# A change to a kernel

A Trainium2 kernel in Tile. Each change is traced through the code before it is run; then its result is given, and at the end why.

## The inputs

From the reference program:

~~~python
D_MODEL = 1024
BATCH = 1
SEQ = 256
DEPTH = 2
GRID_W = 64
CTX_LEN = 256
N_MIXERS = 2
NA_HEADS = 16
NA_HEAD_DIM = D_MODEL // NA_HEADS
NA_WIN_R = 8
NA_WIN_C = 16
NA_QCOLS = 16
NA_KCOLS = NA_QCOLS + NA_WIN_C
DIFF_HEADS = 8
DIFF_HEAD_DIM = 64
DIFF_V_DIM = 2 * DIFF_HEAD_DIM
Q_BLOCK = 128
ROPE_THETA = 10000.0
ROPE_AXIS_DIM = DIFF_HEAD_DIM // 2
D_FF = 2816
N_EXPERTS = 8
TOP_K = 2
D_FF_EXPERT = 3584
NORM_EPS = 1e-6
kernel_name = "hybrid_natten_diffattn_moe_dit"
_drawn_inputs = setup_inputs
def setup_inputs(seed: int = 0) -> dict:
    key = jax.random.key(seed)
    ks = iter(jax.random.split(key, 40))
    D = D_MODEL
    def nrm(shape, scale):
        return jax.random.normal(next(ks), shape, jnp.float32) * scale
    def gain(n):
        return 1.0 + nrm((n,), 0.01)
    inp = {}
    inp["x"] = nrm((BATCH, SEQ, D), 1.0)
    inp["c"] = nrm((BATCH, D), 1.0)
    inp["ctx"] = nrm((BATCH, CTX_LEN, D), 1.0)
    inp["c_ctx"] = nrm((D,), 1.0)
    inp["l0_w_ada"] = nrm((D, 6 * D), 0.5 * D ** -0.5)
    inp["l0_b_ada"] = nrm((6 * D,), 0.02)
    inp["l0_norm_mix"] = gain(D)
    inp["l0_w_qkv"] = nrm((D, 3 * D), D ** -0.5)
    inp["l0_rpb"] = nrm((NA_HEADS, 2 * NA_WIN_R - 1, 2 * NA_WIN_C - 1), 0.1)
    inp["l0_w_o"] = nrm((D, D), D ** -0.5)
    inp["l0_norm_ffn"] = gain(D)
    inp["l0_w_gate"] = nrm((D, D_FF), D ** -0.5)
    inp["l0_w_up"] = nrm((D, D_FF), D ** -0.5)
    inp["l0_w_down"] = nrm((D_FF, D), D_FF ** -0.5)
    inp["l1_w_ada"] = nrm((D, 6 * D), 0.5 * D ** -0.5)
    inp["l1_b_ada"] = nrm((6 * D,), 0.02)
    inp["l1_norm_mix"] = gain(D)
    inp["l1_w_qkv"] = nrm((D, 3 * D), D ** -0.5)
    inp["l1_lambda_q1"] = nrm((DIFF_HEAD_DIM,), 0.1)
    inp["l1_lambda_k1"] = nrm((DIFF_HEAD_DIM,), 0.1)
    inp["l1_lambda_q2"] = nrm((DIFF_HEAD_DIM,), 0.1)
    inp["l1_lambda_k2"] = nrm((DIFF_HEAD_DIM,), 0.1)
    inp["l1_subln"] = gain(DIFF_V_DIM)
    inp["l1_w_o"] = nrm((D, D), D ** -0.5)
    inp["l1_norm_ffn"] = gain(D)
    inp["l1_w_router"] = nrm((D, N_EXPERTS), D ** -0.5)
    inp["l1_w_gate"] = nrm((N_EXPERTS, D, D_FF_EXPERT), D ** -0.5)
    inp["l1_w_up"] = nrm((N_EXPERTS, D, D_FF_EXPERT), D ** -0.5)
    inp["l1_w_down"] = nrm((N_EXPERTS, D_FF_EXPERT, D), D_FF_EXPERT ** -0.5)
    inp["final_norm"] = gain(D)
    return inp
def setup_inputs(seed=0):
    import zlib
    import numpy as np
    out = dict(_drawn_inputs(seed))
    spreads = {}
    factors = {'l0_norm_mix': 8.0,
     'l0_rpb': 8.0,
     'l0_norm_ffn': 8.0,
     'l1_norm_mix': 8.0,
     'l1_lambda_q2': 5.729,
     'l1_lambda_k2': 3.778,
     'l1_subln': 64.0,
     'l1_norm_ffn': 8.0,
     'final_norm': 33.892,
     'l1_lambda_q1': 6.784,
     'l1_lambda_k1': 5.22}
    for name, (base, spread) in spreads.items():
        noise = np.random.default_rng([zlib.crc32(name.encode()), seed]).standard_normal(out[name].shape)
        drawn = base * np.exp(spread * noise) if base else spread * noise
        out[name] = __import__('jax').numpy.asarray(drawn.astype(out[name].dtype))
    for name, factor in factors.items():
        out[name] = (out[name] * factor).astype(out[name].dtype)
    return out
~~~

## The kernel

This version passes the check below. Parts that the changes do not touch are left out, as marked.

~~~python
import math
from contextlib import ExitStack
from itertools import islice
import numpy as np
import concourse.bass as bass
import concourse.tile as tile
from concourse import mybir
F32 = mybir.dt.float32
F32R = mybir.dt.float32r
I32 = mybir.dt.int32
U32 = mybir.dt.uint32
AF = mybir.ActivationFunctionType
OP = mybir.AluOpType
AX = mybir.AxisListType
D = 1024
S = 256
C = 256
T = S + C
KC = D // 128
GRID_W = 64
WIN_R, WIN_C = 8, 16
NH0 = 16
NH1 = 8
FF = 2816
NFF = FF // 128
HALF = NFF // 2
# ... lines 27 to 33 stand in the diff
ADN = (0, 1, 2, 3, 4, 5, 7)
DPULL = 3
AGU = (1,)
LAM_INIT = 0.8 - 0.6 * math.exp(-0.3 * 1)
NEG = -1.0e30
def _cols(v):
    return np.ascontiguousarray(np.asarray(v).reshape(-1, 128).T)
def _consts():
    f = np.float32
    ident = np.eye(128, dtype=f)
    upper = np.triu(np.ones((128, 128), f), 1)
    iota = np.broadcast_to(np.arange(128, dtype=f), (128, 128))
    iota8 = np.broadcast_to(np.arange(8, dtype=f), (128, 8))
    return np.concatenate([ident, upper, iota, iota8], axis=1)
def _rope():
    f = np.float32
    pos = np.arange(S)
    inv = (f(10000.0) ** (-np.arange(0, 32, 2, dtype=f) / f(32))).astype(f)
    cs, sn = np.zeros((128, S), f), np.zeros((128, S), f)
    for p in range(128):
        d = p % 64
        x = (pos // GRID_W if d < 32 else pos % GRID_W).astype(f)
        a = (x * inv[d % 16]).astype(f)
        cs[p] = np.cos(a)
        sn[p] = np.sin(a) * (-1.0 if d % 32 < 16 else 1.0)
    return np.concatenate([cs, sn], axis=1)
CO = {"ident": (0, 128), "upper": (128, 256), "iota": (256, 384), "iota8": (384, 392)}
def _bias_index():
    q = np.arange(S)
    r, c = q // GRID_W, q % GRID_W
    dr = r[None, :] - r[:, None] + WIN_R - 1
    ws = np.clip(c - WIN_C // 2, 0, GRID_W - WIN_C)
    ok = (c[None, :] >= ws[:, None]) & (c[None, :] < ws[:, None] + WIN_C)
    dc = np.where(ok, c[None, :] - c[:, None] + WIN_C - 1, 2 * WIN_C - 1)
    return dr, dc
def prep(inp):
    g = {k: np.asarray(v) for k, v in inp.items()}
    a = {}
    xt = np.concatenate([g["x"][0], g["ctx"][0]], axis=0).T
    a["xT"] = np.ascontiguousarray(xt.reshape(KC, 128, 2, S).transpose(1, 2, 0, 3))
    a["consts"] = _consts()
    a["rope"] = _rope()
    cond = np.stack([g["c"][0], g["c_ctx"]], axis=-1)
    parts = [cond.reshape(KC, 128, 2).transpose(1, 0, 2).reshape(128, 16)]
    parts += [_cols(g["l0_b_ada"]), _cols(g["l1_b_ada"])]
    parts += [_cols(g[n]) for n in ("l0_norm_mix", "l0_norm_ffn", "l1_norm_mix", "l1_norm_ffn")]
    parts += [g["l1_subln"].reshape(128, 1)]
    parts += [g["l1_w_router"].reshape(KC, 128, NE).transpose(1, 0, 2).reshape(128, KC * NE)]
    lam = np.concatenate([g["l1_lambda_q1"], g["l1_lambda_k1"], g["l1_lambda_q2"], g["l1_lambda_k2"]])
    a["lam"] = lam.reshape(1, 256)
    a["small"] = np.concatenate(parts, axis=1)
    a["rows"] = np.stack([g["final_norm"], g["l1_b_ada"][5 * D:]], axis=0)
    rpb = np.pad(g["l0_rpb"], ((0, 0), (0, 0), (0, 1)), constant_values=NEG)
    dr, dc = _bias_index()
    b = rpb[:, dr, dc]
    a["bias"] = np.ascontiguousarray(b.reshape(NH0, 2, 128, S))
    for i in (0, 1):
        w = g[f"l{i}_w_ada"].reshape(KC, 128, 3, UNIT)
        if i == 0:
            w0 = w[:, :, 0].reshape(2, 4, 128, 2, 4, 256)
            a["ada00"] = np.ascontiguousarray(w0.transpose(4, 0, 2, 1, 3, 5).reshape(4, 2, 128, UNIT))
        w = w.reshape(4, 2, 128, 3, 2, 1024)
        a[f"ada{i}"] = np.ascontiguousarray(w.transpose(3, 4, 0, 2, 1, 5).reshape(3, 8, 128, UNIT)[1 - i:])
        w = g[f"l{i}_w_qkv"].reshape(KC, 128, 3, 4, 2, 128)
        qk = w[:, :, :2].transpose(3, 4, 1, 2, 0, 5).reshape(4, 2, 128, UNIT)
        v = w[:, :, 2].transpose(2, 1, 0, 3, 4).reshape(4, 1, 128, UNIT)
        a[f"qkv{i}"] = np.ascontiguousarray(np.concatenate([qk, v], axis=1))
        w = g[f"l{i}_w_o"].reshape(2, 4, 128, 2, 4, 128)
        a[f"wo{i}"] = np.ascontiguousarray(w.transpose(0, 3, 2, 4, 1, 5).reshape(2, 2, 128, UNIT))
# ... lines 103 to 107 left out
    w = gu[..., :3072].reshape(2, NE, 4, 2, 128, 3, 4, 256)
    a["egu"] = np.ascontiguousarray(w.transpose(1, 5, 2, 4, 3, 6, 0, 7).reshape(NE, 12, 128, 2 * UNIT))
    w = gu[..., 3072:].reshape(2, NE, 2, 4, 128, 4, 128)
    a["eboth"] = np.ascontiguousarray(w.transpose(1, 2, 4, 3, 5, 0, 6).reshape(NE, 2, 128, 2 * UNIT))
    w = g["l1_w_down"].reshape(NE, 7, 4, 128, D)
    a["edown"] = np.ascontiguousarray(w.transpose(0, 1, 3, 2, 4).reshape(NE, 7, 128, 2 * UNIT))
# ... lines 114 to 122 left out
        self.on, self.work = False, []
# ... lines 124 to 136 left out
class Stream:
# ... lines 138 to 145 left out
    def order(self, units):
        self.units = units
        self.index = {u[0]: i for i, u in enumerate(units)}
    def ring(self, name, *pools):
        self.rings[name] = [p for p in pools for _ in range(p[1])]
# ... lines 151 to 154 left out
    def pair(self, name):
        ring = self.rings[name]
        i = self.count[name] % len(ring)
        if ring[i] is None:
# ... lines 159 to 172 left out
    def load_to(self, n):
        while self.loaded < min(n, len(self.units)):
            key, ap, cols, _, name = self.units[self.loaded]
            if callable(ap):
                ap = ap()
            if name not in self.rings or ap is None:
                return
            if cols > UNIT:
                t = self.pair(name)
                if t is None:
# ... lines 183 to 192 left out
    def piece(self, n):
        while self.split < min(n, len(self.units)):
# ... lines 195 to 204 left out
            c = slice(o, min(o + PIECE, cols))
            n_ = c.stop - o
# ... lines 207 to 210 left out
            self.nc.scalar.copy(h[:, :n_], r[:, c])
            later(lambda: self.nc.vector.tensor_sub(l[:, :n_], r[:, c], h[:, :n_].bitcast(F32)))
# ... lines 213 to 231 left out
    def unit(self, key, ahead=None):
        i = self.index[key]
        self.split_to(i + 1 + (self.ahead if ahead is None else ahead))
# ... lines 235 to 240 left out
def body(tc, A, out):
    nc = tc.nc
    V, SC, PE, GP = nc.vector, nc.scalar, nc.tensor, nc.gpsimd
# ... lines 244 to 303 left out
    steps = [(e, j) for e in range(NE) for j in range(4)]
# ... lines 305 to 320 left out
    units += expert_units(ORDER[0])
    def mm3(o, sH, sL, mH, mL, start, stop):
        PE.matmul(o, sH, mH, start=start, stop=False)
        PE.matmul(o, sH, mL, start=False, stop=False)
        PE.matmul(o, sL, mH, start=False, stop=stop)
    with ExitStack() as top:
        cp = top.enter_context(tc.tile_pool(name="consts", bufs=1))
# ... lines 328 to 338 left out
        ident = cst("ident")
        ones = cp.tile([128, 128], F32, name="ones")
        GP.memset(ones, 1.0)
        sil = cp.tile([128, KC, 32], F32, name="sil")
        GP.memset(sil, 0.0)
# ... lines 344 to 349 left out
        def ada_out(l, s, lo, n, src):
# ... lines 351 to 354 left out
            if s != 1 and lo <= c < lo + n:
                gn = sm(("nm" if s == 0 else "nf") + str(l))
                for v in range(2):
                    V.scalar_tensor_tensor(scal[:, l, s // 2, v], mod[:, l, s, v, c:c + 8], 1.0, gn,
                                           op0=OP.add, op1=OP.mult)
        def ada_acc(l, s, k, acc):
            w = st.raw_unit(("ada", l, s, k))
            for i in range(2):
                wk = w[:, 1024 * i:1024 * i + 1024]
                for v in range(2):
                    x = sil[:, 2 * (k % 4) + i, v:v + 1]
                    if k % 4 == 0 and i == 0:
                        V.tensor_scalar(acc[v], wk, x, None, op0=OP.mult)
                    else:
                        V.scalar_tensor_tensor(acc[v], wk, x, acc[v], op0=OP.mult, op1=OP.add)
                yield
        def ada_mm(l, s, h, psp, tag):
            p = psp.tile(None, None, tag)
            for k in range(KC):
                w = st.raw_unit(("ada", l, s, 4 * h + k // 2))
                for j in range(4):
                    PE.matmul(p[32 * j:32 * j + 32, :256], sil[:, k, :],
                              w[:, 1024 * (k % 2) + 256 * j:1024 * (k % 2) + 256 * j + 256],
                              start=(k == 0), stop=(k == KC - 1), tile_position=(0, 32 * j),
# ... lines 379 to 381 left out
            SC.copy(adas[:, :256], p[:, :256])
            yield
            p = psp.tile(None, None, tag)
            for q in range(2):
                PE.transpose(p[:, 128 * q:128 * q + 128], adas[:, 128 * q:128 * q + 128], ident)
# ... lines 387 to 389 left out
        def ada_sum(acc, psp, tag):
            p = psp.tile(None, None, tag)
            for v in range(2):
                for j in range(4):
                    PE.matmul(p[32 * j:32 * j + 32, 256 * v:256 * v + 256], ones[:, :32],
                              acc[v][:, 256 * j:256 * j + 256], start=True, stop=True,
                              tile_position=(0, 32 * j), skip_group_check=True)
            SC.copy(adas, p)
        def ada_end(l, s, h, psp, tag):
            p = psp.tile(None, None, tag)
            for q in range(4):
                PE.transpose(p[:, 128 * q:128 * q + 128], adas[:, 128 * q:128 * q + 128], ident)
# ... lines 402 to 404 left out
            if (l, s, h) == (1, 2, 1):
                for j in range(0, 4, 2):
                    p = psp.tile(None, None, tag)
                    for i in range(2):
                        PE.matmul(p[:, 256 * i:256 * i + 256],
                                  ident[:, 32 * (j + i):32 * (j + i) + 1].to_broadcast([128, 128]), adas[:, :256],
                                  start=True, stop=True)
                    c = slice(256 * j, 256 * j + 512)
                    V.tensor_add(g2r[:, c], p, g2r[:, c])
# ... lines 414 to 423 left out
        def ada00(c, psp):
            p = psp.tile(None, None, "o")
            for h in range(2):
                w = st.raw_unit(("ada00", c, h))
                for k4 in range(4):
                    k = 4 * h + k4
                    for j in range(4):
                        PE.matmul(p[32 * j:32 * j + 32, :128], sil[:, k, :],
                                  w[:, 512 * k4 + 128 * j:512 * k4 + 128 * j + 128],
                                  start=(k == 0), stop=(k == KC - 1), tile_position=(0, 32 * j),
                                  skip_group_check=True)
            t = misc.tile([128, 128], F32, name="adas0", bufs=1)
            SC.copy(t, p[:, :128])
            p = psp.tile(None, None, "pt")
            PE.transpose(p[:, :128], t, ident)
            src = p[:, :128].rearrange("r (t c x) -> r x t c", t=2, c=2, x=32)
            b = sm("b0")[:, 0:16].rearrange("r (t c) -> r t c", t=2)[:, :, 2 * c:2 * c + 2]
            cc = slice(2 * c, 2 * c + 2)
            for v in range(2):
                V.tensor_add(mod[:, 0, 0, v].rearrange("r (t c) -> r t c", t=2)[:, :, cc], src[:, v], b)
                V.scalar_tensor_tensor(scal[:, 0, 0, v, cc], mod[:, 0, 0, v, 8 + 2 * c:10 + 2 * c], 1.0,
                                       sm("nm0")[:, cc], op0=OP.add, op1=OP.mult)
# ... lines 446 to 449 left out
        def rstd(ss, n, dim, eps=None):
# ... lines 451 to 453 left out
            if eps is None:
                V.tensor_scalar(v, ss, 1.0 / dim, EPS, op0=OP.mult, op1=OP.add)
            elif isinstance(eps, list):
                for i in range(n):
                    V.scalar_tensor_tensor(v[:, i:i + 1], ss[:, i:i + 1], 1.0 / dim, eps[i],
                                           op0=OP.mult, op1=OP.add)
            else:
                V.scalar_tensor_tensor(v, ss, 1.0 / dim, eps, op0=OP.mult, op1=OP.add)
            V.tensor_scalar(y, v.bitcast(I32), -0.5, float(0x5F3759DF), op0=OP.mult, op1=OP.add)
            V.tensor_scalar(v, v, -0.5, None, op0=OP.mult)
            yf = y.bitcast(F32)
            for _ in range(3):
                for i in range(n):
                    V.scalar_tensor_tensor(t[:, i:i + 1], yf[:, i:i + 1], v[:, i:i + 1], yf[:, i:i + 1],
                                           op0=OP.mult, op1=OP.mult)
                V.scalar_tensor_tensor(yf, t, 1.5, yf, op0=OP.add, op1=OP.mult)
            return yf
        def row_bcast(r, n, p):
            for i in range(n):
                dg = misc.tile([128, 128], F32, name="dg", bufs=3)
                V.tensor_scalar(dg, ident, r[:, i:i + 1], None, op0=OP.mult)
                last = PE.matmul(p[:, 128 * i:128 * i + 128], ones, dg, start=True, stop=True)
            return last
        def warm(n, tag, after=None):
            with tc.issue_after(after.ins) if after else ExitStack():
                p = PT.tile(None, None, tag)
                for _ in range(n):
                    PE.matmul(p[:, :128], ones, ones, start=True, stop=True)
        class Norm:
# ... lines 483 to 486 left out
            def add(self, res, last):
                q = self.ss if self.first else self.sbp.tile([128, S], F32, name="sq", bufs=4)
                SC.activation(q, res, AF.Square)
                if not self.first:
                    (V if last else GP).tensor_add(self.ss, self.ss, q)
                self.first = False
            def sums(self, p, o):
                for i in range(2):
                    PE.matmul(p[:, o + i:o + i + 1], self.ss[:, 128 * i:128 * i + 128], ones[:, 0:1],
# ... lines 496 to 503 left out
            def chunk(self, l, n, k, res, h32=None, split=True):
# ... lines 505 to 507 left out
                V.scalar_tensor_tensor(t, res, scal[:, l, n, v, k:k + 1], self.rb, op0=OP.mult, op1=OP.mult)
                if h32 is not None:
                    SC.activation(h32, t, AF.Identity, bias=b, scale=1.0)
                if split:
                    c = slice(S * v, S * v + S)
                    SC.activation(hH[:, k, c], t, AF.Identity, bias=b, scale=1.0)
# ... lines 514 to 516 left out
        psp = mid.enter_context(tc.tile_pool(name="ps", bufs=1, space=bass.MemoryType.PSUM))
        class PT:
            bufs = {"mm": 3, "s": 2, "pt": 2, "o": 1}
# ... lines 520 to 522 left out
        lp = top.enter_context(tc.tile_pool(name="late", bufs=1, side="right"))
        resL = lp.tile([128, KC, S], F32, name="resL")
        g2r = lp.tile([128, D], F32, name="g2r")
# ... lines 526 to 537 left out
        with tc.tile_pool(name="x0", bufs=1) as xp:
# ... lines 539 to 545 left out
            with tc.manual_schedule(engines={mybir.EngineType.Activation}):
# ... lines 547 to 560 left out
                def first_mm(c, k):
                    for t in range(2):
                        if (c, t) not in ps1:
                            ps1[c, t] = PT.tile(None, None, "pt" if c and t else "mm")
# ... lines 565 to 581 left out
        def residual(l, n, c, p, v):
            V.scalar_tensor_tensor(rr[v][:, c], p[:, :S], gate(l, n, v)[:, c:c + 1], rr[v][:, c],
                                   op0=OP.mult, op1=OP.add)
        def wo_gen(l, oH, oL, nv):
            for n in range(KC):
                w = st.unit(("wo", l, 0, n // 4), 1 - l)
                p = PT.tile(None, None, "mm")
# ... lines 589 to 595 left out
        def wo_rest(l, oH, oL, v, after):
            nm = Norm(sc_p, v)
            tk = slice(S * v, S * v + S)
            for n in range(KC):
                w = st.unit(("wo", l, 1, n // 4))
                p = PT.tile(None, None, "mm")
# ... lines 602 to 612 left out
        at = ap_.enter_context(tc.tile_pool(name="att", bufs=1))
# ... lines 614 to 616 left out
        def evac_q(i, p, n, scale):
            rows = slice(0, 64), slice(64, 128)
            for b in range(2):
                SC.activation(QH[i][rows[b], b, :n], p[rows[b], :n], AF.Copy, scale=scale)
            for b in range(2):
                SC.activation(QH[i][rows[1 - b], b, :n], p[rows[b], :n], AF.Copy, scale=scale)
            H, L = QH[i], QL[i]
            def low():
                for b in range(2):
                    V.scalar_tensor_tensor(L[rows[b], b, :n], p[rows[b], :n], scale, H[rows[b], b, :n].bitcast(F32),
                                           op0=OP.mult, op1=OP.subtract)
# ... lines 628 to 631 left out
        def evac_k(p, kk, n0, n1):
            rows = slice(0, 64), slice(64, 128)
            for b in range(2):
                SC.copy(kk[rows[b], b, n0:n1], p[rows[b], n0:n1])
            def low():
                for b in range(2):
                    V.tensor_sub(kk[rows[1 - b], b, n0:n1], p[rows[b], n0:n1], kk[rows[b], b, n0:n1].bitcast(F32))
            later(low)
        def evac_v(l, g, half, p):
            tb = slice(2 * half, 2 * half + 2)
# ... lines 642 to 647 left out
            SC.copy(H, src)
# ... lines 649 to 655 left out
        def alloc_qk(pair, nq):
            QH[pair] = at.tile([128, 2, nq], F32R, name=f"QH{nq}", bufs=2)
            QL[pair] = at.tile([128, 2, nq], F32R, name=f"QL{nq}", bufs=2)
            for b in range(2):
                GP.memset(QL[pair][64 * (1 - b):64 * (1 - b) + 64, b].bitcast(F32), 0.0)
            KK[pair] = at.tile([128, 2, T], F32R, name="KK", bufs=2)
        def v_gen(l, g):
            w = st.unit(("qkv", l, g, 2), None if l else 0 if g else 1)
            alloc_v(l, g)
            for half in range(2):
                p = PT.tile(None, None, "mm")
                for i in range(2):
                    tb = 2 * half + i
                    o = p[:, 256 * i:256 * i + 256]
                    for k in range(KC):
                        tk = slice(128 * tb, 128 * tb + 128)
# ... lines 672 to 678 left out
        def qkv0_gen(g):
            yield from v_gen(0, g)
            for c in range(2):
# ... lines 682 to 684 left out
                for t in range(2):
                    w = unit_c(u, t)
                    p = PT.tile(None, None, "mm")
# ... lines 688 to 702 left out
        for _ in v_gen(0, 0):
# ... lines 704 to 715 left out
        def score0(i, qb):
            pair, b = divmod(i, 2)
            p = PT.tile(None, None, "s")
            scores(p, pair, b, slice(128 * qb, 128 * qb + 128), slice(0, T))
# ... lines 720 to 722 left out
            V.tensor_scalar(m[:, 1:2], m[:, 0:1], -1.0, None, op0=OP.mult)
            SC.activation(s, s, AF.Exp, bias=m[:, 1:2], scale=1.0, accum_out=m[:, 2:3])
            soft[i, qb] = (s, m)
        def score0c(i):
            pair, b = divmod(i, 2)
            p = PT.tile(None, None, "s")
            for qb in range(2):
                tk = slice(256 + 128 * qb, 384 + 128 * qb)
                scores(p[:, 256 * qb:256 * qb + 256], pair, b, tk, slice(S, T))
# ... lines 732 to 734 left out
            V.tensor_scalar(mc[:, 2:4], mc[:, 0:2], -1.0, None, op0=OP.mult)
            for qb in range(2):
                SC.activation(ec[:, qb], p[:, 256 * qb:256 * qb + 256], AF.Exp, bias=mc[:, 2 + qb:3 + qb],
                              scale=1.0, accum_out=mc[:, 4 + qb:5 + qb])
            soft[i, 2] = (ec, mc)
        def norm0(i, part):
            if not part:
                for qb in range(2):
                    s, m = soft[i, qb]
                    V.reciprocal(m[:, 3:4], m[:, 2:3])
                    V.tensor_scalar(s, s, m[:, 3:4], None, op0=OP.mult)
# ... lines 746 to 748 left out
            for qb in range(2):
                SC.activation(ec[:, qb], ec[:, qb], AF.Copy, scale=mc[:, 6 + qb:7 + qb])
        ptl = {}
        def turn0(i, hf):
# ... lines 753 to 756 left out
            for kc in range(2):
                for qb in range(2):
                    src = soft[i, 2][0][:, qb] if hf == 2 else soft[i, qb][0][:, 256 * hf:256 * hf + 256]
                    PE.transpose(p[:, kc, 128 * qb:128 * qb + 128], src[:, 128 * kc:128 * kc + 128], ident)
            SC.copy(H, p)
# ... lines 762 to 764 left out
        def value0(i, hf):
# ... lines 766 to 780 left out
            r = slice(64 * b, 64 * b + 64)
            SC.copy(o[r], p[64 * (1 - b):64 * (1 - b) + 64])
            def split():
                SC.copy(oH[r, pair], o[r])
# ... lines 785 to 789 left out
        def pull(gen, n):
            for _ in range(n):
# ... lines 792 to 797 left out
        nc.gpsimd.dma_start(lv[:, :S], A["lam"].to_broadcast([128, 256]))
        for i in range(2):
            V.tensor_tensor_reduce(lv[:, 256:320], lv[:, 128 * i:128 * i + 64], lv[:, 128 * i + 64:128 * i + 128],
                                   1.0, 0.0, OP.mult, OP.add, lamt[:, i:i + 1])
# ... lines 802 to 804 left out
        V.tensor_scalar(lamt[:, 5:6], sm("subln"), 1.0 - LAM_INIT, None, op0=OP.mult)
        load_bias(0)
        adq = chain(*[ada_mm(0, s, h, PT, "mm") for s, h in ((1, 0), (1, 1), (2, 0))])
# ... lines 808 to 834 left out
        with tc.manual_schedule(engines={mybir.EngineType.Activation}):
# ... lines 836 to 844 left out
            for i in range(NH0 + 1):
                done = 0
                for n, _ in enumerate(head0(i)):
                    to = PACE[i] * (n + 1) // 9
                    for _ in range(done, to):
# ... lines 850 to 852 left out
            for _ in range(100):
                step()
            for _ in adq:
# ... lines 856 to 872 left out
        nc.gpsimd.dma_start(g2r, A["rows"][1:2].to_broadcast([128, D]))
        aH, aL = {}, {}
        def glu(f, pg, pu):
# ... lines 876 to 881 left out
            SC.copy(aH[f], a)
# ... lines 883 to 886 left out
        for hf in range(2):
            f0 = 0
            if hf == 0:
                ps = [PT.tile(None, None, "mm" if i < 3 else "pt") for i in range(4)]
                us = [st.unit(("gu", f), 1 - f) for f in range(2)]
                for v in range(2):
                    tk = slice(S * v, S * v + S)
                    for f in range(2):
                        for t in range(2):
                            w = unit_c(us[f], t)
                            for k in range(KC):
                                mm3(ps[2 * f + t][:, tk], *w(k), hH[:, k, tk], hL[:, k, tk],
                                    k == 0, k == KC - 1)
                for f in range(2):
                    glu(f, ps[2 * f], ps[2 * f + 1])
                f0 = 2
            for f in range(f0, HALF):
                u = st.unit(("gu", hf * HALF + f))
                pp = []
                for t in range(2):
                    w = unit_c(u, t)
                    p = PT.tile(None, None, "mm")
# ... lines 909 to 914 left out
            if hf == 0:
                while (0, 2, 1) not in ada_done:
                    next(gen1)
                for c in range(KC):
                    w = st.unit(("dn", 0, 0, c))
                    p = PT.tile(None, None, "mm")
# ... lines 921 to 925 left out
            else:
                pull(gen1, 100)
                gen = iter(())
                for v in range(2):
                    nm = Norm(sc_p, v)
                    tk = slice(S * v, S * v + S)
                    for c in range(KC):
                        w = st.unit(("dn", 1, v, c))
                        p = PT.tile(None, None, "mm")
# ... lines 935 to 951 left out
        at = ap_.enter_context(tc.tile_pool(name="att1", bufs=1))
# ... lines 953 to 956 left out
        def rope(p):
# ... lines 958 to 960 left out
            SC.copy(t1, p[:, :S])
            V.stream_shuffle(sw, t1, shuf)
            V.tensor_mul(t2, p[:, :S], trig[:, :S])
            GP.tensor_mul(sw, sw, trig[:, S:])
            GP.tensor_add(t2, t2, sw)
# ... lines 966 to 973 left out
        def qkv1_gen(g):
            for c in range(2):
# ... lines 976 to 978 left out
                for t in range(2):
                    w = unit_c(u, t)
                    p = PT.tile(None, None, "mm")
# ... lines 982 to 988 left out
        def first_qkv1():
            us = st.unit(("qkv", 1, 0, 0)), st.unit(("qkv", 1, 0, 1), 0)
            tiles = [(c, t) for c in range(2) for t in range(2)]
            ps = {ct: PT.tile(None, None, "mm" if i < 3 else "pt") for i, ct in enumerate(tiles)}
            for v in range(2):
                tk = slice(S * v, S * v + S)
                for c, t in tiles:
                    if t >= v:
                        for k in range(KC):
                            mm3(ps[c, t][:, tk], *unit_c(us[c], t)(k), hH[:, k, tk], hL[:, k, tk],
                                k == 0, k == KC - 1)
            for c in range(2):
                alloc_qk(c, S)
                for t in range(2):
                    qk1(c, ps[c, t], t)
            for _ in v_gen(1, 0):
# ... lines 1005 to 1008 left out
        def stage_a1(i):
            a = {}
            for qb in range(2):
                tk = slice(128 * qb, 128 * qb + 128)
                es, m = [], at.tile([128, 8], F32, name="m8", bufs=4)
                for b in range(2):
                    p = PT.tile(None, None, "s")
                    scores(p, i, b, tk, slice(0, T))
                    V.tensor_reduce(m[:, b:b + 1], p, axis=AX.X, op=OP.max)
                    V.tensor_scalar(m[:, 2 + b:3 + b], m[:, b:b + 1], -0.125, None, op0=OP.mult)
                    e = at.tile([128, T], F32, name="sx1", bufs=5)
                    SC.activation(e, p, AF.Exp, bias=m[:, 2 + b:3 + b], scale=0.125,
# ... lines 1021 to 1024 left out
        def stage_b1(i):
# ... lines 1026 to 1028 left out
            for qb in range(2):
                (e0, e1), m = a[qb]
                V.reciprocal(m[:, 6:7], m[:, 5:6])
                V.scalar_tensor_tensor(m[:, 7:8], m[:, 6:7], lamt[:, 4:5], m[:, 4:5], op0=OP.mult, op1=OP.mult)
                V.scalar_tensor_tensor(e0, e1, m[:, 7:8], e0, op0=OP.mult, op1=OP.add)
                V.scalar_tensor_tensor(m[:, 0:1], m[:, 4:5], EPS, m[:, 4:5], op0=OP.mult, op1=OP.mult)
            for hf in range(2):
                p = PT.tile(None, None, "pt").rearrange("p (k q) -> p k q", k=2)
                for kc in range(2):
                    for qb in range(2):
                        kk = 2 * hf + kc
                        PE.transpose(p[:, kc, 128 * qb:128 * qb + 128],
                                     a[qb][0][0][:, 128 * kk:128 * kk + 128], ident)
                SC.copy(H[:, 2 * hf:2 * hf + 2], p)
# ... lines 1043 to 1047 left out
        def stage_c1(i):
# ... lines 1049 to 1051 left out
            vc = slice(128 * c, 128 * c + 128)
# ... lines 1053 to 1057 left out
            SC.activation(o, p[:, :S], AF.Copy, scale=lamt[:, 5:6])
            ohd[i] = (o, q)
        def stage_d1(i, *fill):
            o, q = ohd.pop(i)
            p = PT.tile(None, None, "o")
            for tb in range(2):
                last = PE.matmul(p[:, 256 + tb:257 + tb], q[:, 128 * tb:128 * tb + 128], ones[:, 0:1],
# ... lines 1065 to 1072 left out
            SC.copy(oH[:, i, :S], o)
            V.tensor_sub(oL[:, i, :S], o, oH[:, i, :S].bitcast(F32))
        wra = op_.tile([128, KC, NE], F32, name="wra")
        rcst = op_.tile([128, NE], F32, name="rcst")
        wr = sm("router").rearrange("p (k e) -> p k e", k=KC)
        V.tensor_mul(wra, wr, scal[:, 1, 1, 0].unsqueeze(2).to_broadcast([128, KC, NE]))
        p = PT.tile(None, None, "o")
        for k in range(KC):
            PE.matmul(p[:, :NE], shift(1, 1, 0)[:, k:k + 1].to_broadcast([128, 128]), wr[:, k],
                      start=(k == 0), stop=(k == KC - 1))
        V.tensor_copy(rcst, p[:, :NE])
# ... lines 1084 to 1107 left out
        def wo_part(n, k0, k1):
            if n not in pw:
                pw[n] = PT.tile(None, None, "s" if n in (3, 4) else "mm")
# ... lines 1111 to 1132 left out
        def turn(n):
# ... lines 1134 to 1136 left out
            for tb in range(2):
                r = resL[:, n, 128 * tb:128 * tb + 128]
                PE.transpose(by_token[tb][:, 128 * c:128 * c + 128], r, ident)
            last = PE.matmul(pr[:NE, :S], wra[:, n], resL[:, n], start=(n == 0), stop=(n == KC - 1))
# ... lines 1141 to 1160 left out
        SC.copy(cum[:, 0], cst("upper"))
        SC.copy(cum[:, 1], ones)
        lg, mx, ix, o1, o2, gt, mk, rk = (rt[:, :, 8 * i:8 * i + 8] for i in range(8))
        lgT = adas[:NE, :S]
        SC.copy(lgT, pr[:NE, :S])
        pr = PT.tile(None, None, "s")
        for tb in range(2):
            PE.transpose(pr[:, 8 * tb:8 * tb + 8], lgT[:, 128 * tb:128 * tb + 128], ident[:NE, :NE])
        warm(24, "mm", last)
# ... lines 1170 to 1172 left out
        for tb in range(2):
            V.scalar_tensor_tensor(lg[:, tb], pr[:, 8 * tb:8 * tb + 8], rn[:, tb:tb + 1], rcst, op0=OP.mult, op1=OP.add)
        for tb in range(2):
# ... lines 1176 to 1179 left out
        for tb in range(2):
# ... lines 1181 to 1187 left out
        hT = resL.rearrange("p k s -> p (k s)").rearrange("p (b d) -> p b d", b=2)
        for tb in range(2):
            SC.activation(hT[:, tb, :512], y[:, tb, :512], AF.Copy, scale=rn[:, tb:tb + 1])
        for tb in range(2):
            SC.activation(hT[:, tb, 512:], by_token[tb], AF.Copy, scale=rn[:, tb:tb + 1])
        for tb in range(2):
            SC.copy(y[:, tb, 512:], by_token[tb])
        V.tensor_copy(mk, mkr.bitcast(F32))
        V.tensor_copy(rk, pk[:, 0:16].rearrange("p (b e) -> p b e", b=2))
        ep = top.enter_context(tc.tile_pool(name="exp", bufs=1, side="right"))
# ... lines 1198 to 1200 left out
        dis, scat, xg = {}, {}, {}
        blocks, order = list(BLOCKS[0]), list(ORDER[0])
        banks = {n: [PT.tile(None, None, n) for _ in range(c)] for n, c in PT.bufs.items()}
        used = dict.fromkeys(banks, 0)
        aTs, xgs = ([ep.tile(shape, F32, name=f"{n}{i}") for i in range(2)]
                    for n, shape in (("aT", [128, 2, 3, 128]), ("xg", [128, KC, 96])))
        scats = [ep.tile([128, S], F32R, name=f"scat{i}") for i in range(2)]
        oe = [low[:, 1536:], ep.tile([128, 512], F32, name="oe")]
        def bank(n):
            used[n] += 1
            return banks[n][(used[n] - 1) % len(banks[n])]
        def slots_of(e):
            return 32 * blocks[e]
# ... lines 1214 to 1218 left out
        def slots(e, d, n):
            p = bank("o")
            for tb in range(2):
                PE.transpose(p[:n, 128 * tb:128 * tb + 128], d[:, tb], ident)
            scat[e] = scats[turn_of[e] % 2]
            SC.copy(scat[e][:n], p[:n, :256])
        def gather_half(hf, d, u, tag, n):
            p = bank(tag)
            for c in range(4):
                k = 4 * hf + c
                for tb in range(2):
                    PE.matmul(p[:, n * c:n * c + n], hT[:, tb, 128 * k:128 * k + 128], d[:, tb],
                              start=(tb == 0), stop=(tb == 1))
            for c in range(4):
                k = 4 * hf + c
                a, b, pc = scal[:, 1, 1, 0, k:k + 1], shift(1, 1, 0)[:, k:k + 1], p[:, n * c:n * c + n]
                if hf:
                    SC.activation(u[:, k, :n], pc, AF.Identity, bias=b, scale=a)
                else:
                    V.tensor_scalar(u[:, k, :n], pc, a, b, op0=OP.mult, op1=OP.add)
        def gather(e):
            xg[e] = xgs[turn_of[e] % 2]
            for hf in range(2):
                gather_half(hf, dis[e], xg[e], ("o", "pt")[hf], slots_of(e))
        def natural(pd, tiles):
            for g in range(4):
                r = slice(32 * g, 32 * g + 32)
                c = slice(256 * g, 256 * g + 256)
                for b, p in enumerate(pd):
                    V.tensor_mul(tiles[g // 2][32 * b:32 * b + 32, 256 * (g % 2):256 * (g % 2) + 256], p[r], g2r[r, c])
                if g % 2:
                    yield
        def collect(e, pd):
            n = slots_of(e)
            for hf, _ in enumerate(natural(pd, oe)):
                c = slice(512 * hf, 512 * hf + 512)
                SC.copy(eH[:n, c], oe[hf][:n])
                V.tensor_sub(eL[:n, c], oe[hf][:n], eH[:n, c].bitcast(F32))
        def add_rows(e, p, tb, c):
            V.scalar_tensor_tensor(y[:, tb, c], p, gts[:, tb, e:e + 1], y[:, tb, c], op0=OP.mult, op1=OP.add)
        def scatter(e, hf):
            c = slice(512 * hf, 512 * hf + 512)
            n = slots_of(e)
            for tb in range(2):
                p = bank(("o", "pt")[tb])
                s = scat[e][:n, 128 * tb:128 * tb + 128]
                PE.matmul(p, s, eH[:n, c], start=True, stop=False)
                PE.matmul(p, s, eL[:n, c], start=False, stop=True)
                add_rows(e, p, tb, c)
        turn_of = {e: t for t, e in enumerate(order)}
        rk1 = mp.tile([128, 2, 8], F32, name="rk1")
        rks = mp.tile([128, 2, 8], F32, name="rks")
        V.scalar_tensor_tensor(rk1, rk, 1.0, mk, op0=OP.add, op1=OP.mult)
        V.tensor_scalar(rks, rk1, -1.0, None, op0=OP.add)
        dis[0] = dispatch(0, rks, slots_of(0))
# ... lines 1274 to 1279 left out
        def first_gates():
            slots(0, dis[0], slots_of(0))
            pk = bank("o")
            for tb in range(2):
                PE.matmul(pk[:, :8], ones, mk[:, tb], start=(tb == 0), stop=(tb == 1))
# ... lines 1285 to 1287 left out
            V.scalar_tensor_tensor(key[:, 0], cnt, 8.0, i8, op0=OP.mult, op1=OP.subtract)
# ... lines 1289 to 1292 left out
            V.tensor_scalar(key[:, 2], key[:, 2], 0.0, float(NE - 1), op0=OP.max, op1=OP.min)
            V.tensor_copy(ordi, key[:, 2])
            expert.extend(nc.values_load(ordi[0:1, r:r + 1], engines=[mybir.EngineType.SP], min_val=0,
                                         max_val=NE - 1) for r in range(1, NE))
            pm = mp.tile([128, 8, 8], F32, name="pm")
            px = mp.tile([128, 8, 8], F32, name="px")
            V.tensor_tensor(pm, i8.unsqueeze(1).to_broadcast([128, 8, 8]),
                            key[:, 2].unsqueeze(2).to_broadcast([128, 8, 8]), op=OP.is_equal)
            def placed(o, x):
                V.tensor_tensor(px, pm, x.unsqueeze(1).to_broadcast([128, 8, 8]), op=OP.mult)
# ... lines 1303 to 1312 left out
            for tb in range(2):
                V.tensor_scalar(gt[:, tb], o1[:, tb], gs[:, tb, 3:4], None, op0=OP.mult)
                V.scalar_tensor_tensor(gt[:, tb], o2[:, tb], gs[:, tb, 4:5], gt[:, tb], op0=OP.mult, op1=OP.add)
                placed(gts[:, tb], gt[:, tb])
            placed(key[:, 3], cnt)
            V.memset(caps[:, 0:6], 96.0)
            V.memset(caps[:, 6:8], 64.0)
            V.tensor_scalar(key[:, 4, 0:1], key[:, 3, 4:5], 64.0, -32.0, op0=OP.is_le, op1=OP.mult)
            V.tensor_scalar(caps[:, 4:6], caps[:, 4:6], key[:, 4, 0:1], None, op0=OP.add)
            V.tensor_sub(key[:, 4], key[:, 3], caps)
            V.tensor_scalar(key[:, 4], key[:, 4], 0.0, None, op0=OP.max)
            V.tensor_reduce(key[:, 0, 0:1], key[:, 4], axis=AX.X, op=OP.max)
            V.tensor_copy(cnti[:, 1:2], key[:, 0, 0:1])
            V.scalar_tensor_tensor(key[:, 0, 0:1], key[:, 3, 4:5], -64.0, key[:, 0, 0:1], op0=OP.add, op1=OP.max)
            V.tensor_copy(cnti[:, 0:1], key[:, 0, 0:1])
        act = {}
        pds = {}
        turned = {}
        def quarters(out, w, lhs, rhs, c0, start):
            for g in range(4):
                PE.matmul(out[32 * g:32 * g + 32, :w], lhs(g), rhs[:, c0 + w * g:c0 + w * g + w],
                          start=start, stop=False, tile_position=(0, 32 * g), skip_group_check=True)
        def gate_up(e, j, hf, ps):
            if j < 3:
                keys, w = [("egu", e, 4 * j + 2 * hf + u) for u in range(2)], 512
            else:
                keys, w = [("eboth", e, hf)], 256
            parts = [(key, i, c0) for key in keys for i in range(2) for c0 in range(0, UNIT, 4 * w)]
            for x, (key, i, c0) in enumerate(parts):
                k = 4 * hf + x
                r = st.raw_unit(key)[i]
                for b in range(blocks[e]):
                    quarters(ps[b], w, lambda g: xg[e][:, k, 32 * b:32 * b + 32], r, c0, k == 0)
        def transposes(i):
            e, j = at(i)
            nb, w = blocks[e], 256 if j < 3 else 128
            s = act.pop(i)
            t = turned[i] = aTs[i % 2]
            for q in range(w // 128):
                p = bank("pt")
                for b in range(nb):
                    PE.transpose(p[:, 128 * b:128 * b + 128], s[:, b * w + 128 * q:b * w + 128 * q + 128], ident)
                (SC.copy if q else V.tensor_copy)(t[:, q, :nb], p[:, :128 * nb].rearrange("p (b s) -> p b s", b=nb))
        def down(i):
            e, j = at(i)
            nb = blocks[e]
            t = turned.pop(i)
            if j == 0:
                pa = bank("s")
                pds[e] = [pa[:, :256], pa[:, 256:512]]
                if nb > 2:
                    pds[e].append(bank("s")[:, :256])
            p = pds[e]
            for u in range(2 if j < 3 else 1):
                r = st.raw_unit(("edown", e, 2 * j + u))
                for f in range(4):
                    g, q = divmod(4 * u + f, 2 if j < 3 else 1)
                    for b in range(nb):
                        quarters(p[b], 256, lambda _: t[:, q, b, 32 * g:32 * g + 32], r[f // 2], D * (f % 2),
                                 j == 0 and u == 0 and f == 0 and b != 1)
        def at(i):
            return order[steps[i][0]], steps[i][1]
        def run(i0, i1):
            for i in range(i0, i1):
                e, j = at(i)
                t = steps[i][0]
                n_ = order[t + 1] if t + 1 < NE else None
                l_ = order[t - 1] if t else None
                nb = blocks[e]
                s = ess[i % 2]
                ps = [bank("mm") for _ in range(nb)]
                gate_up(e, j, 0, ps)
                if i:
# ... lines 1386 to 1391 stand in the diff
                    slots(n_, dis[n_], slots_of(n_))
                elif j == 3 and n_ is not None:
                    gather(n_)
                gate_up(e, j, 1, ps)
                w = 256 if j < 3 else 128
                for b, p in enumerate(ps):
                    o = s[:, w * b:w * b + w]
                    SC.activation(o, p[:, :w], AF.Silu)
                    V.tensor_mul(o, o, p[:, w:2 * w])
                act[i] = s
                if i:
# ... lines 1403 to 1422 stand in the diff
                yield
        def final_norm(y, halves):
            two = st.pair("moe")
            fin, z = two if len(two) == 2 else (two[0][:, :UNIT], two[0][:, UNIT:])
            fin, z = fin[:, :D], z.rearrange("p (b d) -> p b d", b=2)
            nc.sync.dma_start(fin, A["rows"][0:1].to_broadcast([128, D]))
            ss = ep.tile([128, 4], F32, name="fss")
            for hf, _ in zip(range(2), halves):
# ... lines 1431 to 1447 stand in the diff
            run(0, 4)
        kept = [dict(d) for d in (act, pds, turned, xg, dis, scat)]
        kept_st = st.loaded, dict(st.raw), dict(st.count), dict(used)
        def rest(a):
            blocks[:], order[:] = BLOCKS[a], ORDER[a]
            turn_of.update({e: t for t, e in enumerate(order)})
            for d, k in zip((act, pds, turned, xg, dis, scat), kept):
                d.clear()
                d.update(k)
            st.loaded, st.raw, st.count = kept_st[0], dict(kept_st[1]), dict(kept_st[2])
            used.update(kept_st[3])
            st.order(units[:dense_units] + expert_units(order))
            with tc.manual_schedule(engines=pes):
                run(4, len(steps))
                i = len(steps) - 1
                transposes(i)
                down(i)
                final_norm(y, last_expert(order[-1], pds.pop(order[-1])))
        def past():
            rk2 = ep.tile([128, 2, 8], F32, name="rk2")
            xof = st.fixed["moe", 0][0]
            bufs = [st.fixed["moe", i] for i in range(1, 5)]
            def load(n, e, u):
                bufs.append(bufs.pop(0))
                return st.load_pair(bufs[-1], of_rank(n, e, u))
            for more in range(2):
                for e in range(NE):
                    V.tensor_scalar(rk2[:, :, e:e + 1], rks[:, :, e:e + 1], caps[:, e:e + 1], -128.0 * more,
                                    op0=OP.subtract, op1=OP.add)
                    d = dispatch(e, rk2, 128)
                    slots(e, d, 128)
                    xo = xof[:, :D].rearrange("p (k s) -> p k s", k=KC)
                    for hf in range(2):
                        gather_half(hf, d, xo, "o", 128)
                    pd = [bank("s") for n in range(2)]
                    for j in range(7):
                        pp = [bank("mm") for t in range(2)]
                        n, w, nu = ("egu", 256, 4) if j < 6 else ("eboth", 128, 2)
                        for u in range(nu):
                            both = load(n, e, (4 * (j // 2) if j < 6 else 0) + u)
                            for x in range(KC // nu):
                                i, c0 = divmod(8 * w * x, UNIT)
                                r = both[i][:, c0:c0 + 8 * w].rearrange("p (g t c) -> p t g c", g=4, t=2)
                                k = KC // nu * u + x
                                gs = slice(2 * (j % 2), 2 * (j % 2) + 2) if j < 6 else slice(0, 4)
                                for t in range(2):
                                    PE.matmul(pp[t].rearrange("p (g c) -> p g c", c=w), xo[:, k], r[:, t, gs],
                                              start=(k == 0), stop=(k == KC - 1))
                        s = ess[0][:, :512]
                        SC.activation(s, pp[0], AF.Silu)
                        V.tensor_mul(s, s, pp[1])
                        p = bank("mm")
                        for f in range(4):
                            PE.transpose(p[:, 128 * f:128 * f + 128], s[:, 128 * f:128 * f + 128], ident)
                        aT = ess[1][:, :512]
                        SC.copy(aT, p)
                        r = load("edown", e, j)
                        for f in range(4):
                            for hf in range(2):
                                q = D * (f % 2) + 512 * hf
                                PE.matmul(pd[hf], aT[:, 128 * f:128 * f + 128], r[f // 2][:, q:q + 512],
                                          start=(j == 0 and f == 0), stop=(j == 6 and f == 3))
                    for hf in range(2):
                        c = slice(512 * hf, 512 * hf + 512)
                        V.tensor_mul(oe[hf], pd[hf], g2r[:, c])
                        for tb in range(2):
                            p = bank("o")
                            PE.matmul(p, scat[e][:, 128 * tb:128 * tb + 128].bitcast(F32), oe[hf], start=True, stop=True)
                            add_rows(e, p, tb, c)
            final_norm(y, iter(range(2)))
        more = nc.values_load(cnti[0:1, 0:1], min_val=0, max_val=S)
# ... lines 1519 to 1537 left out
~~~

## The check

Each version is built for the chip and then run in the instruction-level simulator with its race detector on. The run must end, and the outputs must be finite and agree with the reference within bounds. A version can fail by a data race, a semaphore race, a deadlock, NaN or inf, wrong values, a read of memory that it has not written, or a refusal by the build. The simulator fills memory that was never written with NaN and refuses most reads of bytes that still belong to an earlier tile. Tile gives a tile its slot at its first write; tiles of one tag take their slots in the order in which the code first writes them, while other ready work may be reordered; a deadlock over slots is found when the kernel is built.

## Change 1, to the kernel above

~~~diff
--- before.py
+++ after.py
@@ -27,7 +27,7 @@
 NE = 8
 FE = 3584
 BLOCKS = ((3, 3, 3, 3, 2, 2, 2, 2), (3, 3, 3, 3, 3, 3, 2, 2))
-ORDER = ((0, 7, 1, 6, 2, 5, 3, 4), (0, 7, 1, 2, 6, 3, 4, 5))
+ORDER = ((0, 7, 1, 6, 2, 5, 3, 4), (0, 7, 1, 2, 3, 4, 5, 6))
 EPS = 1e-6
 UNIT = 2048
 PIECE = 1024
@@ -1386,6 +1386,8 @@
                     transposes(i - 1)
                 if j in (1, 2) and l_ is not None:
                     scatter(l_, j - 1)
+                if j == 2 and n_ is None:
+                    last_rows(e)
                 if j == 1 and n_ is not None:
                     dis[n_] = dispatch(n_, rks, slots_of(n_))
                 if j == 2 and n_ is not None:
@@ -1403,20 +1405,37 @@
                     down(i - 1)
                     if j == 0:
                         collect(l_, pds.pop(l_))
+        rest_of = hT.rearrange("p b d -> p (b d)")
+        scq, g2q, oq = rest_of[:, 0:512], rest_of[:, 512:768], rest_of[:, 1024:1536]
+        def last_rows(e):
+            d = dis[e]
+            p = bank("o")
+            for b in range(2):
+                for tb in range(2):
+                    o = 256 * b + 128 * tb
+                    four = rest_of[:, 1536 + o:1664 + o]
+                    V.tensor_copy(four.rearrange("p (g s) -> p g s", g=4),
+                                  d[:, tb, 32 * b:32 * b + 32].unsqueeze(1).to_broadcast([128, 4, 32]))
+                    PE.transpose(p[:, o:o + 128], four, ident)
+            SC.copy(scq, p)
+            for g in range(4):
+                SC.copy(g2q[32 * g:32 * g + 32], g2r[32 * g:32 * g + 32, 256 * g:256 * g + 256])
         def last_expert(e, pd):
-            n = slots_of(e)
             idle = bank("pt")
-            def keep(m):
-                for _ in range(m):
-                    PE.matmul(idle[:, :128], ones, ones, start=True, stop=True)
-            keep(9)
+            for _ in range(4):
+                PE.matmul(idle[:, :128], ones, ones, start=True, stop=True)
+            for b, p in enumerate(pd):
+                V.tensor_mul(oq[:, 256 * b:256 * b + 256], p, g2q)
             ps = {}
-            for hf, _ in enumerate(natural(pd, oe)):
+            for hf in range(2):
                 for tb in range(2):
                     p = ps[hf, tb] = bank("mm" if hf or tb else "o")
-                    PE.matmul(p, scat[e][:n, 128 * tb:128 * tb + 128].bitcast(F32), oe[hf][:n], start=True, stop=True)
-                if not hf:
-                    keep(3)
+                    for g in range(2):
+                        r = slice(64 * hf + 32 * g, 64 * hf + 32 * g + 32)
+                        for b in range(2):
+                            o = 256 * b + 128 * tb
+                            PE.matmul(p[:, 256 * g:256 * g + 256], scq[r, o:o + 128], oq[r, 256 * b:256 * b + 256],
+                                      start=(b == 0), stop=(b == 1), tile_position=(64 * hf + 32 * g, 0))
             for hf in range(2):
                 for tb in range(2):
                     add_rows(e, ps[hf, tb], tb, slice(512 * hf, 512 * hf + 512))
@@ -1431,17 +1450,16 @@
                 c = slice(512 * hf, 512 * hf + 512)
                 for tb in range(2):
                     SC.activation(adas, y[:, tb, c], AF.Square, accum_out=ss[:, 2 * hf + tb:2 * hf + tb + 1])
-                    GP.tensor_mul(z[:, tb, c], y[:, tb, c], fin[:, c])
+                    if not hf:
+                        GP.tensor_mul(z[:, tb, c], y[:, tb, c], fin[:, c])
             V.tensor_scalar(ss[:, 0:2], ss[:, 0:2], 1.0 / D, EPS, op0=OP.mult, op1=OP.add)
             r = rstd(ss[:, 2:4], 2, D, ss[:, 0:2])
             for tb in range(2):
-                for hf in range(2):
-                    c = slice(512 * hf, 512 * hf + 512)
-                    if tb:
-                        SC.activation(z[:, tb, c], z[:, tb, c], AF.Copy, scale=r[:, tb:tb + 1])
-                    else:
-                        V.tensor_scalar(z[:, tb, c], z[:, tb, c], r[:, tb:tb + 1], None, op0=OP.mult)
-                    (SC if tb else nc.sync).dma_start(out[0, 128 * tb:128 * tb + 128, c], z[:, tb, c])
+                rows = slice(128 * tb, 128 * tb + 128)
+                V.scalar_tensor_tensor(z[:, tb, 512:], y[:, tb, 512:], r[:, tb:tb + 1], fin[:, 512:], op0=OP.mult, op1=OP.mult)
+                nc.sync.dma_start(out[0, rows, 512:], z[:, tb, 512:])
+                SC.activation(z[:, tb, :512], z[:, tb, :512], AF.Copy, scale=r[:, tb:tb + 1])
+                (SC if tb else nc.sync).dma_start(out[0, rows, :512], z[:, tb, :512])
         first_gates()
         pes = {mybir.EngineType.PE, mybir.EngineType.Activation, mybir.EngineType.DVE}
         with tc.manual_schedule(engines=pes):
~~~

### Trace

1. The hunks, in order.
- `ORDER[1]` becomes `(0, 7, 1, 2, 3, 4, 5, 6)`; it drives `order`, `turn_of` and `expert_units` in `rest(1)`.
- `run` calls `last_rows(e)` at `j == 2` of the last expert.
- New views `scq`, `g2q`, `oq`, `four` of `hT`, which is `resL`. `last_rows` writes them through one `bank("o")`. `last_expert` replaces `natural` and the single matmul by two `V.tensor_mul` and row-tiled matmuls into `ps[hf, tb]`; `keep(9)` and `keep(3)` become 4 idle matmuls.
- `final_norm`: the GpSimd product stays for `hf == 0` only; the upper half of `z` comes from one `scalar_tensor_tensor`; four output DMAs remain.

2. Does the last expert always have two blocks, as `for b in range(2)` assumes? `ORDER[0]` ends in 4 and `BLOCKS[0][4] = 2`. The new `ORDER[1]` ends in 6 and `BLOCKS[1][6] = 2`. So `n = 64`, `dis[e]` has 64 columns and `pd` is `[pa[:, :256], pa[:, 256:512]]`. Both orders still begin with 0, as the shared `run(0, 4)` needs, and hold each expert once.

3. The new order puts three-block experts 1 to 5 in a row. Do the two "s" banks suffice? `down` at `j == 0` takes two banks for such an expert. It runs in step (t, 1), since `down(i - 1)` lags by one. `collect(l_, pds.pop(l_))` runs in step (t, 0), after the last `down` of the previous expert. The old sums are read one step before the banks are rewritten. `xgs` and `scats` alternate by `turn_of[e] % 2`, which is recomputed in `rest`.

4. Is `hT` dead when `last_rows` overwrites it? `rest_of` is [128, 2048]. Its reader `gather_half` last runs in `gather(n_)` at step (6, 3); `last_rows` runs at step (7, 2). The ranges are `scq` 0:512, `g2q` 512:768, `oq` 1024:1536 and `four` 1536+o:1664+o for o = 0, 128, 256, 384, ending at 2048. They are disjoint and in bounds. `past()` also gathers from `hT`; whether it can follow `rest` on one path is decided in lines 1519 to 1537, which are left out.

5. Who writes the operands of `last_rows` first? `dis[e]` is written at step (6, 1) by `dispatch(n_, ...)`, and no later dispatch occurs in turn 7 because `n_` is None; the body of `dispatch` is left out. Each `four` is [128 tokens, 4 × 32], four copies of 32 slot columns. Its transpose fills `p[:, o:o + 128]`, so the four trips cover all 512 columns of the bank, and partition 32g+s holds slot 32b+s. Each transpose only overwrites its own columns. The single "o" bank was just read by `add_rows` of `scatter(l_, 1)`, a cross-engine pair on one tile that Tile orders. `SC.copy(scq, p)` then reads 512 written columns.

6. `g2q` quadrant g receives `g2r[32g:32g+32, 256g:256g+256]`, so all 128 × 256 elements are written. In `quarters`, quadrant g of `pd[b]` holds output columns 256g to 256g+255 for the 32 slots of block b. `V.tensor_mul(oq[...], p, g2q)` therefore multiplies matching columns, with one PSUM input, one SBUF input and all operands starting at partition 0.

7. The new matmuls, for value. With hf = 0, tb = 0: g = 0 has `r` = 0:32, tile (0, 0), output columns 0:256; g = 1 has `r` = 32:64, tile (32, 0), output columns 256:512. With hf = 1 the rows are 64:96 and 96:128. Shapes are K = 32, M = 128, N = 256. The tile row equals the start partition of `scq[r, ...]` and `oq[r, ...]`, and the tile column 0 equals the output's start partition. The model column is 256(2hf + g), which matches `slice(512 * hf, 512 * hf + 512)` in `add_rows`.

8. Do the start flags spoil a sum? In each bank the sequence is g0 b0 (start), g0 b1 (stop), g1 b0 (start), g1 b1 (stop). The Trainium skill, in "PSUM — Partial Sum Buffer", states that a first matmul clears the written-bits of the whole bank but leaves the data. The g = 0 group is closed before g = 1 starts, so its sum survives and nothing accumulates onto it again.

9. Which banks do these writes share? `ps[0, 0]` is the "o" bank; `ps[0, 1]`, `ps[1, 0]`, `ps[1, 1]` are three successive "mm" banks out of three, all distinct. Each `p` is one bank of 512 fp32 columns. Both `p[:, 0:256]` and `p[:, 256:512]` span all 128 partitions, hence all four quadrants. The write of g0 b1 comes from row tile 0 and the next PE instruction, g1 b0, from row tile 32, into the same bank and quadrants.

10. Is that pair ordered? The Trainium skill, in "TensorE: Matmul & The Clock Gate", states that matmuls start and end in program order, yet those in distinct row groups run concurrently, a few nanoseconds apart. Program order thus lets the two writes overlap. The Trainium skill, in "PSUM — Partial Sum Buffer", states that different row tiles may not access one bank at the same time, that software must synchronise them, and that disjoint columns do not avoid the collision. No instruction of another engine stands between the two matmuls in the `g` loop, and Tile gives two TensorE instructions queue order only. The same pair recurs for (0, 32) in `ps[0, 1]` and (64, 96) in `ps[1, 0]` and `ps[1, 1]`. This is an unsynchronised PSUM bank conflict, four times over.

11. The removed `natural(pd, oe)` carried the waits PE-after-DVE on `oe`. They are replaced by data dependencies on `oq` and `scq`, both written under `resL` before the read. The idle matmuls write a "pt" bank that nothing reads.

12. `final_norm`. `z[:, tb, :512]` is written by GpSimd at `hf == 0` and scaled in place by ScalarE. `z[:, tb, 512:]` is written as (`y` × `r`) × `fin`, with SBUF inputs at partition 0, before its DMA reads it. The four DMAs cover rows 0:128 and 128:256 by columns 0:512 and 512:1024, each once. The sums `ss[:, 0:4]` are unchanged, so the values agree with the old form up to rounding.

13. Weighing. Steps 2 to 8, 11 and 12 give correct indices, written operands and correct sums, the open question of `past()` in step 4 apart. Steps 9 and 10 give a conflict that lies in the instruction sequence itself and is reached on either `rest` path, at the first `ps[0, 0]` bank. A refusal by the builder of the row tile at 96 or of the shared bank is possible but not shown by any printed line, and so ranks below. The expected first failure is the PSUM bank conflict between row tiles, reported as a data race.

Verdict before the run: it fails with a data race (chance of passing: 17 in 100).

### Result

The version failed with a data race.

~~~text
PsumBankConflict: PSUM bank conflict (core 0): PE WRITE(ps_o_9022) and the earlier PE WRITE(ps_o_9022) both use PSUM bank 0, partitions 0-31, and nothing orders them: the earlier instruction is PE instruction #10335 and engine PE is only synchronized with PE instructions through #10329. PSUM collision: two Tensor Engine matmuls from different row tiles (stationary operands at SBUF partitions 0 and 32, tiling mode 32x128) write the same PSUM bank quadrant (partitions 0-127 and 0-127) without ordering. The PE array runs different row tiles of one tiling mode concurrently; on trn2 this is NRT error 1004 (PSUM_COLLISION) at 4 or more fp32 columns per matmul and silently wrong sums at 1-2 columns.
Prior Instruction I-15014 :  PE Matmult wait:S[DVE_49]>=2031 out=[dt.float32@ps_o_9022_set:[[512, 128], [1, 256]]] in=[dt.float32@resL_82_set+1280:[[2048, 32], [1, 256]], dt.float32@resL_82_set+256:[[2048, 32], [1, 128]]] start_tensor_calc=False stop_tensor_calc=True tile_size=(32, 128) tile_position=(0, 0) 
Current Instruction I-15015 :  PE Matmult out=[dt.float32@ps_o_9022_set+256:[[512, 128], [1, 256]]] in=[dt.float32@resL_82_set+66560:[[2048, 32], [1, 256]], dt.float32@resL_82_set+65536:[[2048, 32], [1, 128]]] start_tensor_calc=True stop_tensor_calc=False tile_size=(32, 128) tile_position=(32, 0) 
~~~

## Trying a fix

Steps 9 and 10 found this fault. `ps_o_9022` is `ps[0, 0]`; I-15014 is g = 0, b = 1 at tile (0, 0), and I-15015, whose output starts at +256, is g = 1, b = 0 at tile (32, 0). Each bank needs one row tile only: index banks by `hf, g` and let `tb` choose the columns.

~~~diff
--- before.py
+++ after.py
@@ -1429,15 +1429,17 @@
             ps = {}
             for hf in range(2):
-                for tb in range(2):
-                    p = ps[hf, tb] = bank("mm" if hf or tb else "o")
-                    for g in range(2):
-                        r = slice(64 * hf + 32 * g, 64 * hf + 32 * g + 32)
+                for g in range(2):
+                    p = ps[hf, g] = bank("mm" if hf or g else "o")
+                    r = slice(64 * hf + 32 * g, 64 * hf + 32 * g + 32)
+                    for tb in range(2):
                         for b in range(2):
                             o = 256 * b + 128 * tb
-                            PE.matmul(p[:, 256 * g:256 * g + 256], scq[r, o:o + 128], oq[r, 256 * b:256 * b + 256],
+                            PE.matmul(p[:, 256 * tb:256 * tb + 256], scq[r, o:o + 128], oq[r, 256 * b:256 * b + 256],
                                       start=(b == 0), stop=(b == 1), tile_position=(64 * hf + 32 * g, 0))
             for hf in range(2):
                 for tb in range(2):
-                    add_rows(e, ps[hf, tb], tb, slice(512 * hf, 512 * hf + 512))
+                    for g in range(2):
+                        c0 = 512 * hf + 256 * g
+                        add_rows(e, ps[hf, g][:, 256 * tb:256 * tb + 256], tb, slice(c0, c0 + 256))
                 yield
         def final_norm(y, halves):
~~~

Rows 0, 32, 64 and 96 now write one "o" and three distinct "mm" banks, so no two row tiles share a bank. The bank count stays four. The tb = 0 sum closes before tb = 1 starts, and clearing bits keeps its data. Eight `add_rows` calls of 256 columns cover 2 × 1024 once each. The remaining risk is a second fault in the new `final_norm`, `last_rows` or a left-out line, which the first stop hid. Chance of passing: 86 in 100.

The patched version passed the check.

The pass confirms that one row tile per bank removes the reported fault; the patched version was not run on a chip. The patch cures it and keeps the change's row tiling. It gives up neighbouring row tiles after every second matmul, now after every fourth, and doubles the `add_rows` calls to eight. "Each bank needs one row tile only" names one cure; an explicit wait between row tiles is another.

## Why change 1 failed

The rule that decides the case is in the message and in step 10: without synchronisation, different row tiles of one tiling mode must not write one bank and quadrant, whatever the columns. Before the change, `last_expert` made one matmul into each bank of `ps`, from operands starting at partition 0. The message gives error 1004 at four or more fp32 columns per matmul, and these have 256, so a chip would be expected to raise it (not run).

The trace in hindsight. Steps 9 and 10 decided it, and the message bears them out. One sentence of step 1 is false: `last_rows` does not write all the views through `bank("o")`. Only `scq` comes from that bank, `four` and `g2q` are copied from `d` and `g2r`, and `oq` is written in `last_expert`, by the `V.tensor_mul` of step 6. The verdict does not rest on it. The three further pairs of step 10 follow from the code, but the first conflict ended the check before they were reached. The result settles step 13's doubt: the build accepted the shared bank and the row tile at 96. Step 4 rested on left-out lines for `past()`, and step 5 on the body of `dispatch`. The patched version still overwrites `hT` in `last_rows` and passed, but the printed lines do not show whether `past()` can follow `rest` on one path.

To carry over. When a change adds matmuls whose `tile_position` differs in the row, list the PSUM bank and quadrants that each row tile writes. Disjoint columns of one bank do not separate them. Where two row tiles of one tiling mode write the same bank and quadrant and nothing orders them, move one to another bank or quadrant, or put a wait or an explicit drain between them.
